# A change to a kernel

A Trainium2 kernel in raw Bass. Each change is traced through the code before it is run; then its result is given, and at the end why.

## The inputs

From the reference program:

~~~python
D_MODEL = 1024
BATCH = 1
SEQ = 512
DEPTH = 1
CHUNK = 64
N_META = 16
EPS = 1e-6
D_MIX = D_MODEL
M_HEADS = 4
M_HEAD_DIM = (D_MIX // 2) // M_HEADS
M_WIDTH = M_HEADS * M_HEAD_DIM
CONV_W = 4
F_HEADS = 8
F_HEAD_DIM = (D_MIX - M_WIDTH) // F_HEADS
F_WIDTH = F_HEADS * F_HEAD_DIM
Q_BLOCK = 128
PROJ_SIZES = (M_WIDTH, M_WIDTH, M_WIDTH, M_WIDTH, M_HEADS, M_HEADS, F_WIDTH, F_WIDTH, F_WIDTH, F_HEADS)
PROJ_DIM = 4 * M_WIDTH + 2 * M_HEADS + 3 * F_WIDTH + F_HEADS
PEER_HEADS = 8
N_KEYS = 128
N_EXPERTS = N_KEYS * N_KEYS
PEER_TOPK = 16
PEER_QDIM = 256
PEER_HALF = PEER_QDIM // 2
PEER_TOKEN_BLOCK = 128
D_FF = 2816
FOURIER_GROUPS = 8
FOURIER_GROUP_DIM = 64
D_FOURIER = FOURIER_GROUPS * FOURIER_GROUP_DIM
D_SCONV = 512
SCONV_WIDTH = 3
DN_HEADS = 4
DN_HEAD_DIM = 128
D_DN = DN_HEADS * DN_HEAD_DIM
DN_CONV_WIDTH = 3
N_BRANCH = 3
PROJ_SIZES_2 = (D_FOURIER, 3 * D_SCONV, 3 * D_DN, D_DN, 2 * DN_HEADS, 2 * DN_HEADS, N_BRANCH * D_MODEL)
def setup_inputs(seed=0):
    out = dict(first_inputs(seed))
    for name, value in second_inputs(seed + 1).items():
        if name != "x":
            out[name + "_2"] = value
    return out
def setup_inputs(seed=0):
    import zlib
    import numpy as np
    out = dict(_drawn_inputs(seed))
    spreads = {}
    factors = {'b_igate': 8.0,
     'm_out_norm': 4.64,
     'f_q_norm': 8.0,
     'f_k_norm': 8.0,
     'norm_ffn': 5.503,
     'dn_norm_2': 4.165}
    for name, (base, spread) in spreads.items():
        noise = np.random.default_rng([zlib.crc32(name.encode()), seed]).standard_normal(out[name].shape)
        drawn = base * np.exp(spread * noise) if base else spread * noise
        out[name] = __import__('jax').numpy.asarray(drawn.astype(out[name].dtype))
    for name, factor in factors.items():
        out[name] = (out[name] * factor).astype(out[name].dtype)
    return out
~~~

## The kernel

This version passes the check below. Parts that the changes do not touch are left out, as marked.

~~~python
from contextlib import ExitStack
import numpy as np
import concourse.bass as bass
from concourse import mybir
ALU = mybir.AluOpType
ACT = mybir.ActivationFunctionType
AX = mybir.AxisListType
F32 = mybir.dt.float32
F32R = mybir.dt.float32r
U32 = mybir.dt.uint32
P = 128
D = 1024
META = 16
T = 512
L = T + META
HL = L // 2
DC = D // P
EPS = 1e-6
NEG = -1e30
TB = [(META + b * P, P) for b in range(T // P)] + [(0, META)]
MH, FH, FD = 4, 8, 64
PH, NK, TOPK = 8, 128, 16
FF = 2816
FT = FF // P
# ... lines 25 to 31 stand in the diff
SLOT = 12 * P
WIDE = 512
LINE = 64
ROW = 9 * LINE
def const_tables():
    i = np.arange(P)
    f = np.float32
    c = {}
    c["ident"] = np.eye(P)
    c["ones"] = np.ones((P, P))
    j = np.arange(2 * 16)
    c["pick_pair"] = (j[None, :] == 14 + i[:, None] // FD)
    c["pick_eight"] = np.tile((np.arange(56)[None, :] // 8 == 3), (P, 1))
    c["pick_all"] = np.tile(j[None, :] == 15, (P, 1))
    c["below"] = np.where(i[None, :] >= i[:, None], 0.0, NEG)
    c["above"] = np.where(i[None, :] <= i[:, None], 0.0, NEG)
    c["strict_f"] = np.where(i[None, :] < i[:, None], 0.0, -NEG)
    c["strict_b"] = np.where(i[None, :] > i[:, None], 0.0, -NEG)
    c["sub"] = (i[:, None] // SUB != i[None, :] // SUB)
    c["iota"] = np.tile(i[None, :], (P, 1))
    def sel(rows, cols, pairs, v):
        m = np.zeros((P, cols))
        for r, q in pairs:
            m[r, q] = v
        return m
    c["sel_i"] = sel(16, 4, [(h, h) for h in range(4)], 1)
    c["sel_nf"] = sel(16, 4, [(4 + h, h) for h in range(4)], -1)
    c["bc_nm"] = np.concatenate([sel(4, P, [(h, slice(None))], -1) for h in range(4)], 1)
    c["spread_all"] = np.zeros((P, 8 * P))
    c["spread_all"][SPREAD_AT:SPREAD_AT + 8] = np.repeat(np.eye(8), P, 1)
    c["hot"] = sel(P, 8, [(64 * (1 - h % 2) + 8 + h, h) for h in range(8)], -1)
    c["bc_g"] = np.concatenate([sel(16, P, [(8 + h, slice(None))], 1) for h in range(8)], 1)
    c["bc_g"][SPREAD_AT:SPREAD_AT + 16] = np.repeat(np.eye(16), FD, 1)
    c["sel_gf"] = sel(16, 8, [(8 + h, h) for h in range(4)], 1)
    c["sel_gb"] = sel(16, 8, [(8 + h, h) for h in range(4, 8)], 1)
    c["sel_beta"] = sel(16, 8, [(h, h) for h in range(8)], 1)
    g = np.arange(64)
    w = 2 * np.pi * np.outer(g, g) / 64
    z = np.zeros((64, 64))
    c["dft_c"] = np.block([[np.cos(w), z], [z, np.cos(w)]]) / 8.0
    c["dft_s"] = np.block([[np.sin(w), z], [z, np.sin(w)]]) / 8.0
    return {k: np.ascontiguousarray(v, dtype=f) for k, v in c.items()}
CONST_COLS = {}
_at = 0
for _k, _n in [("ident", P), ("ones", P), ("pick_pair", 32), ("pick_all", 32), ("pick_eight", 56), ("below", P), ("above", P), ("strict_f", P),
               ("strict_b", P), ("sub", P), ("iota", P), ("sel_i", 4), ("sel_nf", 4), ("bc_nm", 4 * P),
               ("hot", 8), ("spread_all", 8 * P), ("bc_g", 8 * P), ("sel_gf", 8), ("sel_gb", 8),
               ("sel_beta", 8), ("dft_c", P), ("dft_s", P)]:
    CONST_COLS[_k] = (_at, _n)
    _at += _n
NCONST = _at
PARAM_COLS = {}
_at = 0
for _k, _n in [("norm_mix", 8), ("norm_ffn", 8), ("gains2", 48), ("conv1", 32), ("m_out", 4), ("fq", 2),
               ("fk", 2), ("bias1", 1), ("sconv", 12), ("dnconv", 36), ("alog", 1), ("dt", 1), ("dn", 1)]:
    PARAM_COLS[_k] = (_at, _n)
    _at += _n
NPARAM = _at
class Steps:
    def __init__(self, sem, names, looped=False):
        self.sem, self.names, self.looped = sem, list(names), looped
        self.index = {n: i for i, n in enumerate(self.names)}
        assert len(self.index) == len(self.names)
    def at(self, eng, name, turn=0):
        v = turn * len(self.names) + (self.index[name] + (1 if self.looped else 0))
        if not isinstance(v, int) or v > 0:
            eng.wait_ge(self.sem, v)
    def done(self, ins):
        ins.then_inc(self.sem, 1)
class Env:
    pass
def stream(e, sp, name, nxt):
    w, n = e.w[name], e.w[name].shape[0]
    cols = w.shape[2]
    g0 = e.base[name]
    def load(it, j):
        sp.wait_ge(e.lo_done, it * SLOTS + (g0 + j - SLOTS + 1))
        sp.dma_start(e.ring[:, (g0 + j) % SLOTS, 0:cols],
                     w[it * SLOTS + j]).then_inc(e.slot_full[(g0 + j) % SLOTS], 16)
    groups = n // SLOTS - 1
# ... lines 112 to 188 left out
class Queries:
    N = 2 * PH
    def __init__(self, nc, e, nxt, out, w, third, unit, keys, q, val, idx, rest):
# ... lines 192 to 195 left out
        self.unit, self.meta_in = unit, e.sem("meta2")
# ... lines 197 to 214 left out
    def first_unit(self, act):
        e, k = self.e, self.w.base + self.N
        act.wait_ge(e.slot_full[k % SLOTS], 16 * (k // SLOTS + 1))
        self.nc.scalar.activation(self.unit, e.ring[:, k % SLOTS, 0:D], ACT.Copy).then_inc(e.hi_done, 1)
# ... lines 219 to 224 left out
    def pe(self, pe):
# ... lines 226 to 249 left out
        keep_warm(self.nc, e, 7, 8)
# ... lines 251 to 343 left out
def phase_peer(nc, e, nxt, x, wt, spare, val, idx, idxf, k, tb, mb, own):
# ... lines 345 to 376 left out
    def pe_program(pe):
# ... lines 378 to 402 left out
        def mix(it, g, first=False, last=False):
# ... lines 404 to 441 left out
        keep_warm(nc, e, 2, 10)
# ... lines 443 to 786 left out
def keep_warm(nc, e, bank, n):
    for _ in range(n):
        nc.tensor.matmul(e.ps[:, bank, 0:P], e.c["ident"], e.c["ident"])
# ... lines 790 to 793 left out
class Close:
# ... lines 795 to 823 left out
    def pe_total(self, pe):
# ... lines 825 to 833 left out
        keep_warm(self.nc, e, self.bank + 1, 3)
        pe.wait_ge(self.by_act, DC)
        folded_sum(e.sq[:, (DC - 1) % 2], False).then_inc(self.total, 1)
        keep_warm(self.nc, e, self.bank + 1, 5)
# ... lines 838 to 849 left out
        step, free = len(self.tk.parts), 4 // len(self.tk.parts)
# ... lines 851 to 897 left out
class Ffn:
# ... lines 899 to 937 left out
    def pe(self, pe):
        nc, e, tk = self.nc, self.e, self.tk
        pe.sem_inc(self.taken, SLOTS)
        keep_warm(nc, e, 0, 12)
# ... lines 942 to 1062 left out
        self.eng, self.sem, self.n = eng, sem, 0
# ... lines 1064 to 1070 left out
class Mixer:
# ... lines 1072 to 1089 left out
        self.folded, self.one, self.one_out = e.sem("mx_folded"), e.sem("mx_one"), e.sem("mx_one_out")
        self.two, self.odd_out, self.spectrum = e.sem("mx_two"), e.sem("mx_odd_out"), e.sem("mx_spectrum")
# ... lines 1092 to 1108 left out
    def pe(self, pe):
        nc, e, b = self.nc, self.e, self.b
        M = nc.tensor.matmul
        at = slice(SPREAD_AT, SPREAD_AT + 16)
# ... lines 1113 to 1162 left out
        keep_warm(nc, e, 0, 12)
        for n, (w, k) in enumerate(self.tiles):
            p, before = self.bank(n)
            tk = KEPT if self.kept(n) else EVERY
            w.wait(pe, 0, k)
            if before is not None:
                pe.wait_ge(self.taken, before + 1)
# ... lines 1170 to 1192 left out
        p, before = self.bank(len(self.tiles))
        pe.wait_ge(self.taken, before + 1)
        keep_warm(nc, e, 2 * p, 6)
# ... lines 1196 to 1198 left out
        at = slice(SPREAD_AT, SPREAD_AT + 16)
# ... lines 1200 to 1286 left out
        at = slice(SPREAD_AT, SPREAD_AT + 16)
        r, cut = e.r1, KEPT.cols
        step, tap = Tally(dve, self.sconv_step), Tally(dve, self.tap)
# ... lines 1290 to 1434 left out
class Inner:
# ... lines 1436 to 1466 left out
    def pe(self, pe):
        nc, e, g, st = self.nc, self.e, self.g, self.st
        M = nc.tensor.matmul
        at = slice(SPREAD_AT, SPREAD_AT + 16)
# ... lines 1471 to 1509 left out
        for n in range(self.N):
            p, before = self.bank(n)
            self.w.wait(pe, 0, n)
            if before is not None:
                pe.wait_ge(self.taken, before + 1)
# ... lines 1515 to 1535 left out
        at, cut = slice(SPREAD_AT, SPREAD_AT + 16), KEPT.cols
# ... lines 1537 to 1587 left out
        at, cut, r = slice(SPREAD_AT, SPREAD_AT + 16), KEPT.cols, e.r1
# ... lines 1589 to 1688 left out
        hot, add = self.e.c["hot"], self.nc.gpsimd.tensor_scalar
# ... lines 1690 to 1693 left out
class Heads:
# ... lines 1695 to 1711 left out
    def orders(self):
# ... lines 1713 to 1722 left out
        first, behind = {3: ("back", 1), 4: ("back", 3)}, {2: ("back", 0), 3: ("back", 2)}
        for n in range(-1, last + 1):
            pe += [("scores", n + 1)] * (n + 1 < last) + ([first[n]] if n in first else [])
            pe += [("mix", self.pair(n - 1))] * (n > 0 and self.closes(n - 1)) + [("turn", n)] * (0 <= n < last)
            pe += [behind[n]] if n in behind else []
# ... lines 1728 to 1771 left out
        step, heads = (T if b else T // 2) if len(hs) == 2 else 2 * T, len(hs)
# ... lines 1773 to 1777 left out
    def pe(self, pe):
# ... lines 1779 to 1781 left out
        for step in self.pe_order:
# ... lines 1783 to 1803 left out
            elif what == "sum":
                h, b = step[1:]
                if b == 0:
                    self.after_act(pe, "guard")
                    keep_warm(nc, e, 3, 2)
# ... lines 1809 to 1832 left out
            elif what == "turn":
                n = step[1]
                hs, b, t0, _ = self.place(n)
                if n == 0:
                    self.after_act(pe, "rows", 2)
                    keep_warm(nc, e, 4, 4)
# ... lines 1839 to 1850 left out
            elif what == "mix":
# ... lines 1852 to 1856 left out
                if pair == 0:
                    keep_warm(nc, e, 6, 5)
# ... lines 1859 to 1877 left out
        for step in self.act_order:
# ... lines 1879 to 1937 left out
        for step in self.dve_order:
# ... lines 1939 to 2014 left out
class Out:
# ... lines 2016 to 2023 left out
    def pe(self, pe):
# ... lines 2025 to 2027 left out
        keep_warm(nc, e, 0, 7)
# ... lines 2029 to 2103 left out
class Rest:
# ... lines 2105 to 2118 left out
    def pe(self, pe):
        nc, e, b = self.nc, self.e, self.b
        keep_warm(nc, e, 4, 3)
# ... lines 2122 to 2127 left out
        keep_warm(nc, e, 4, 7)
# ... lines 2129 to 2203 left out
                low(n)
                dve.wait_ge(self.taken, n + 1)
                V.tensor_tensor(b.merged[:, n, cut], b.merged[:, n, cut], x, ALU.add).then_inc(self.merged, 1)
            else:
                V.tensor_copy(b.y[:, n - DC, cut], z).then_inc(self.taken, 1)
                low(n)
        self.close.dve_finish(dve)
    def low(self, eng, ops, i):
        b, cut = self.b, KEPT.cols
        eng.wait_ge(self.b_hi, 4 + i + 1)
        if i:
            eng.wait_ge(self.b_lo, 4 + i)
        ops.tensor_tensor(b.br2[1][:, i], self.e.sq[:, i, cut], b.br2[0][:, i].bitcast(F32),
                          ALU.subtract).then_inc(self.b_lo, 1)
    def pool(self, pool):
        b, cut = self.b, KEPT.cols
        for i in (0, 2):
            self.low(pool, self.nc.gpsimd, i)
        for n in range(DC):
            pool.wait_ge(self.m_hi, n + 1)
            self.nc.gpsimd.tensor_tensor(b.m[1][:, n], b.merged[:, n, cut], b.m[0][:, n].bitcast(F32),
                                         ALU.subtract).then_inc(self.m_lo, 1)
        self.close.pool_sums(pool)
class Chain:
    GROUPS = [("in",), ("args", "save"), ("exps",), ("x1", "eb"), ("tr1", "hold", "unit"), ("tre",), ("p2", "trf", "kd"),
              ("p2e",), ("p4",), ("p4e", "z2"), ("p8",), ("p8e", "z3"), ("p16",), ("p16e", "z4"), ("z5p",), ("z5", "z5a"),
              ("fw",), ("fwe", "zte"), ("f2",), ("f2e", "v1e"), ("v4",), ("v4e",), ("vn",), ("vne",), ("o",), ("oe",)]
    HEAD = [("in",), ("args",), ("exps",), ("x1",), ("fz",), ("tr1",), ("tre",), ("p2",), ("p2e", "kd"), ("p4",),
            ("p4e", "z2"), ("p8",), ("p8e", "z3"), ("z4p",), ("z4",), ("fw",), ("zte",), ("vn",), ("vne",), ("o",),
            ("oe",)]
    ON = {"PE": ("in", "tr1", "p2", "p4", "p8", "p16", "z4p", "z5p", "fw", "f2", "v4", "vn", "o"),
          "ACT": ("save", "exps", "eb", "tre", "p2e", "p4e", "p8e", "p16e", "z5a", "fwe", "f2e", "vne"),
          "POOL": ("trf", "unit")}
    def __init__(self, sem, d, p, start):
        self.sem, self.d, self.p = sem, d, p
        self.before, self.turn = {}, {}
        n = 0
        if d:
            self.before["zero", None], self.turn["zero", None], n = 0, start - 1, 1
        at = start
        for c in (range(len(CHUNKS)) if d == 0 else range(len(CHUNKS) - 1, 0, -1)):
            for group in (self.GROUPS if c else self.HEAD):
                group = [x for x in group if x != "save" or self.makes(c)]
                for name in group:
                    self.before[name, c], self.turn[name, c] = n, at
                n += len(group)
                at += 1 if c else 0.5
    def makes(self, c):
        return (c <= 2) == (self.d == 0)
    def wait(self, eng, name, c):
        if self.before[name, c]:
            eng.wait_ge(self.sem, self.before[name, c])
def turns(flows, engine):
    rest = sum(Chain.ON.values(), ())
    steps = [(f.turn[step], i, f, *step) for i, f in enumerate(flows) for step in f.before]
    steps = [s for s in steps if (s[3] in Chain.ON[engine] if engine in Chain.ON else s[3] not in rest)]
    return [s[2:] for s in sorted(steps, key=lambda s: s[:2])]
def phase_delta(nc, e, g, z, w, out, kept):
    flows = [Chain(e.sem(f"dl{d}{p}"), d, p, start) for d, p, start in FLOWS]
    c = e.c
    q, kk, v = z[:, 0:4], z[:, 4:8], z[:, 8:12]
    after, strict = [c["below"], c["above"]], [c["strict_f"], c["strict_b"]]
    pieces = e.ps.rearrange("p b (x h c) -> p b x h c", x=2, h=2)
    def place(f, j, rows, n):
        return pieces[0:rows, 2 * flows.index(f) + j // 2, j % 2, :, 0:n]
    def tiny(f, s):
        return place(f, s, P, SUB)
    def corner(x, i):
        return x[i * SUB:(i + 1) * SUB, :, i * SUB:(i + 1) * SUB]
    def both(f, m):
        return pieces[0:m, 2 * flows.index(f), :, :, 0:m]
    def chunk(n):
        t0, m = CHUNKS[n]
        return slice(t0, t0 + m), m
    def cut(x, m):
        return x[0:m, :, 0:m]
    with nc.Block() as block:
        @block.tensor
        def _(pe):
            M, TR = nc.tensor.matmul, nc.tensor.transpose
# ... lines 2284 to 2291 stand in the diff
                k = kk[:, pair, t]
                A, B, C, E = (place(f, j, m, m) for j in range(4))
                wide = place(f, 3, m, P)
                ident = c["ident"][0:m, 0:m]
                U, V = ([cut(x[:, i], m) for i in range(2)] for x in (b.u, b.v))
                zz, zt, D = cut(b.zz if n else b.z, m), cut(b.et, m), V[1]
                c3 = b.c
                def prod(dst, lhsT, rhs):
                    for h in range(2):
                        mm = M(dst[:, h], lhsT[:, h], rhs[:, h])
                    return mm
                def tiles(s, *terms):
                    for h in range(2):
                        for i in range(P // SUB):
                            at = slice(i * SUB, (i + 1) * SUB)
                            for j, (lhsT, rhs) in enumerate(terms):
                                mm = M(tiny(f, s)[at, h], lhsT(h, at), rhs(h, at), start=(j == 0),
                                       stop=(j == len(terms) - 1))
                    return mm
                def held(s):
                    return lambda h, at: c3[at, h, s]
                def first(x):
                    return lambda h, at: x[at, h, at]
                def unit(h, at):
                    return c["ident"][at, at]
                f.wait(pe, name, n)
                if name == "in":
                    row = halves(g.rows)[:, f.d, t]
                    for h in range(2):
                        i = 4 * f.d + 2 * f.p + h
                        mm = M(place(f, 0, P, m)[:, h], c["bc_g"][:, i * P:(i + 1) * P], row)
                    if n == 0 or f.makes(n):
                        mm = prod(C, k, k)
                    if n and f.makes(n):
                        mm = prod(E, k, q[:, pair, t])
                elif name == "tr1":
                    for h in range(2):
                        mm = TR(A[:, h], D[:, h], ident)
                    if n and f.makes(n):
                        for h in range(2):
                            TR(B[:, h], k[:, h], ident)
                            mm = TR(C[:, h], v[:, 2 * f.p + h, t], ident)
                elif name == "p2":
                    if n:
                        tiles(0, (first(U[0]), first(D)))
                        mm = tiles(1, (first(D), first(U[0])))
                    else:
                        prod(A, U[0], D)
                        prod(B, D, U[0])
                        for h in range(2):
                            mm = TR(wide[:, h], k[:, h], c["ident"])
                elif name == "p4" and n:
                    tiles(0, (held(1), held(0)))
                    tiles(1, (held(0), held(1)))
                    mm = tiles(2, (held(1), held(2)))
                elif name == "p4":
                    prod(A, V[1], V[0])
                    prod(B, V[0], V[1])
                    mm = prod(C, V[1], zz)
                elif name == "p8" and n:
                    tiles(0, (held(1), held(0)))
                    tiles(1, (held(0), held(1)))
                    mm = tiles(2, (held(1), held(2)))
                elif name == "p8":
                    prod(A, V[0], V[1])
                    prod(C, V[1], zz)
                    for h in range(2):
                        mm = TR(wide[:, h], v[:, 2 * f.p + h, t], c["ident"])
                elif name == "p16":
                    tiles(1, (held(0), held(1)))
                    mm = tiles(2, (held(1), held(2)))
                elif name == "z5p":
                    mm = tiles(2, (unit, held(2)), (held(1), held(2)))
                elif name == "z4p":
                    mm = prod(C, V[0], zz)
                elif name == "fw":
                    if n:
                        prod(A, U[1], zz)
                        prod(B, zz, U[1])
                    for h in range(2):
                        mm = TR(C[:, h], zz[:, h], ident)
                elif name == "f2":
                    prod(A, U[1], U[0])
                    prod(C, U[0], zt)
                    mm = prod(wide, k, b.S)
                elif name == "v4":
                    mm = prod(C, V[0], zt)
                elif name == "vn":
                    mm = prod(place(f, 0, m, P), zt, (b.z if n else b.w)[0:m])
                elif name == "o":
                    o, up = place(f, 2, P, m), place(f, 3, P, P)
                    for h in range(2):
                        if n:
                            M(o[:, h], b.S[:, h], b.qd[:, h, 0:m], start=True, stop=False)
                            M(o[:, h], b.w[0:m, h], b.at[0:m, h, 0:m], start=False, stop=True)
                        mm = M(up[:, h], b.kd[0:m, h], b.w[0:m, h])
                mm.then_inc(f.sem, 1)
        @block.scalar
        def _(act):
            A_ = nc.scalar.activation
            for f, name, n in turns(flows, "ACT"):
                b = w[f.d, f.p]
                t, m = chunk(n)
                A, AB = place(f, 0, m, m), both(f, m)
                U, V = b.u[0:m, :, :, 0:m], b.v[0:m, :, :, 0:m]
                f.wait(act, name, n)
                if name == "exps":
                    A_(cut(b.et, m), U[:, 0], ACT.Exp)
                    ins = A_(V[:, 0], U[:, 1], ACT.Exp, scale=-1.0)
                elif name == "eb":
                    ins = A_(b.eb[:, :, 0:m], place(f, 0, P, m), ACT.Exp)
                elif name == "save":
                    ins = A_(kept[f.p, n][0], pieces[:, 2 * flows.index(f) + 1], ACT.Copy)
                elif name == "tre":
                    ins = A_(U[:, 0], A, ACT.Copy)
                    if n and f.makes(n):
                        A_(kept[f.p, n][1][:, 0], place(f, 1, P, P), ACT.Copy)
                        ins = A_(kept[f.p, n][1][:, 1], place(f, 2, P, P), ACT.Copy)
                elif name == "fwe":
                    ins = A_(U, AB, ACT.Copy)
                elif name in ("p2e", "p4e", "p8e") and n:
                    ins = A_(b.c[:, :, 0:2].rearrange("p h s c -> p s h c"), both(f, P)[..., 0:SUB], ACT.Copy)
                elif name == "z5a":
                    for i in (0, 1):
                        ins = A_(corner(b.zz, i), tiny(f, 2)[i * SUB:(i + 1) * SUB], ACT.Copy)
                elif name == "p16e":
                    ins = A_(b.c[:, :, 1], tiny(f, 1), ACT.Copy)
                elif name in ("p2e", "p4e"):
                    ins = A_(V, AB, ACT.Copy)
                elif name in ("p8e", "f2e"):
                    ins = A_(V[:, 0], A, ACT.Copy)
                elif name == "vne":
                    ins = A_(b.w[0:m], place(f, 0, m, P), ACT.Copy)
                ins.then_inc(f.sem, 1)
# ... lines 2426 to 2434 stand in the diff
                        ins = nc.gpsimd.tensor_tensor(b.c[at, :, 2], corner(b.v[:, 1], i),
                                                      c["ident"][at, at].unsqueeze(1).broadcast_to([SUB, 2, SUB]), ALU.add)
                else:
                    ins = nc.gpsimd.tensor_tensor(b.u[:, 1], b.u[:, 0], c["sub"].unsqueeze(1).broadcast_to([P, 2, P]),
                                                  ALU.mult)
                ins.then_inc(f.sem, 1)
        @block.vector
        def _(dve):
            V_ = nc.vector
            TT, STT = V_.tensor_tensor, V_.scalar_tensor_tensor
            order = turns(flows, "DVE")
            written = {}
            for f, name, n in order:
                b = w[f.d, f.p]
                f.wait(dve, name, n)
                if name == "zero":
                    V_.memset(b.zz, 0.0)
                    V_.memset(b.S, 0.0).then_inc(f.sem, 1)
                    continue
                t, m = chunk(n)
                pair = slice(2 * f.p, 2 * f.p + 2)
                edge = 0 if f.d else m - 1
                A, C, E, wide = place(f, 0, m, m), place(f, 2, m, m), place(f, 3, m, m), place(f, 3, m, P)
                U, V = b.u[0:m, :, :, 0:m], b.v[0:m, :, :, 0:m]
                zz, zt = cut(b.z, m), cut(b.et, m)
                col = 8 * n + 4 * f.d + 2 * f.p
                def mask(x):
                    return x[0:m, 0:m].unsqueeze(1).broadcast_to([m, 2, m])
                def over(x):
                    return x.unsqueeze(2).broadcast_to([m, 2, P])
                if name == "args":
                    for i, x in enumerate((after, strict)):
                        for h in range(2):
                            ins = STT(out=U[:, i, h], in0=A[:, h], scalar=g.gcol[0:m, col + h:col + h + 1],
                                      in1=x[f.d][0:m, 0:m], op0=ALU.subtract, op1=ALU.add)
                elif name == "x1":
                    if n and not f.makes(n):
                        other = flows[[(x.d, x.p) for x in flows].index((1 - f.d, f.p))]
                        dve.wait_ge(other.sem, other.before["p2", n])
                    for h in range(2):
                        ins = STT(out=V[:, 1, h], in0=kept[f.p, n][0][:, 0, h] if n else C[:, h], scalar=g.nbcol[0:m, col + h:col + h + 1],
                                  in1=V[:, 0, h], op0=ALU.mult, op1=ALU.mult)
                elif name == "fz":
                    V_.memset(b.zz, 0.0)
                    ins = TT(zz, V[:, 1], mask(c["ident"]), ALU.add)
                elif name == "hold":
                    TT(b.at, kept[f.p, n][0][:, 1], zt, ALU.mult)
                    ins = TT(b.qd[:, :, 0:m], q[:, pair, t], b.eb[:, :, 0:m], ALU.mult)
                elif name == "kd" and n:
                    TT(b.kd, kept[f.p, n][1][:, 0], over(b.et[:, :, edge]), ALU.mult)
                    ins = TT(b.w, kept[f.p, n][1][:, 1], over(g.bcol[:, col:col + 2]), ALU.mult)
                elif name == "kd":
                    ins = TT(b.kd[0:m], wide, over(b.et[0:m, :, edge]), ALU.mult)
                elif name == "z5":
                    for i in (2, 3):
                        ins = V_.tensor_copy(corner(b.zz, i), tiny(f, 2)[i * SUB:(i + 1) * SUB])
                elif name in ("z2", "z3", "z4") and n:
                    ins = TT(b.c[:, :, 2], b.c[:, :, 2], tiny(f, 2), ALU.add)
                elif name in ("z2", "z4"):
                    ins = TT(zz, zz, C, ALU.add)
                elif name == "z3":
                    TT(zz, zz, C, ALU.add)
                    ins = TT(b.w[0:m], wide, over(g.bcol[0:m, col:col + 2]), ALU.mult)
                elif name == "zte":
                    ins = V_.tensor_copy(zt, C)
                elif name == "v1e":
                    TT(zt, zt, C, ALU.add)
                    for h in range(2):
                        ins = STT(out=b.z[0:m, h], in0=wide[:, h], scalar=g.nbe[0:m, col + h:col + h + 1],
                                  in1=b.w[0:m, h], op0=ALU.mult, op1=ALU.add)
                elif name == "v4e":
                    ins = TT(zt, zt, C, ALU.add)
                elif name == "oe" and n == 0:
                    ins = V_.tensor_copy(b.S, place(f, 3, P, P))
                elif name == "oe":
                    if (f.p, n) in written:
                        dve.wait_ge(*written[f.p, n])
                        TT(out[:, pair, t], out[:, pair, t], place(f, 2, P, m), ALU.add)
                    else:
                        V_.tensor_copy(out[:, pair, t], place(f, 2, P, m))
                        written[f.p, n] = (f.sem, f.before["oe", n] + 1)
# ... lines 2516 to 2525 left out
    def __init__(self, region, at=0):
# ... lines 2527 to 2554 left out
        e.sem = sem
# ... lines 2556 to 2563 left out
        e.eps, e.one, e.zero, e.eps4, e.spare = (misc[:, i:i + 1] for i in (0, 1, 2, 4, 5))
# ... lines 2565 to 2574 left out
        at = 0
# ... lines 2576 to 2737 left out
        for at, p in parts:
# ... lines 2739 to 2803 left out
~~~

## The check

Each version is built for the chip and then run in the instruction-level simulator with its race detector on. The run must end, and the outputs must be finite and agree with the reference within bounds. A version can fail by a data race, a semaphore race, a deadlock, NaN or inf, wrong values, a read of memory that it has not written, or a refusal by the build. The simulator fills memory that was never written with NaN and refuses most reads of bytes that still belong to an earlier tile. The race detector takes semaphore waits and drains, with what follows from them, as order. Queue order serves between TensorE's matmuls and transposes, except in the row-tile case below; on another engine it does not order a compute instruction's write after an earlier compute instruction's read, whatever the distance. It also counts as data races, when nothing orders them, two engines on one PSUM bank and 32-partition quadrant, reads included; two matmuls from different row tiles of one tiling mode into one bank and quadrant; and two Pool instructions in which different Q7 cores both read or both write the same 16 partitions, the cores being counted from each operand's start partition. A wait on an engine's compute instruction covers its earlier compute instructions. Most reads of SBUF or PSUM bytes last written under another tensor's name are refused, padding included.

## Change 1, to the kernel above

~~~diff
--- before.py
+++ after.py
@@ -25,7 +25,7 @@
 DH = 4
 CHUNKS = [(0, META)] + [(META + i * P, P) for i in range(T // P)]
 NCH = len(CHUNKS)
-FLOWS = [(0, 0, 8), (0, 1, 3), (1, 0, 0), (1, 1, 6)]
+FLOWS = [(0, 0, 3), (0, 1, 3), (1, 0, 0), (1, 1, 0)]
 SUB = 32
 SPREAD_AT = 32
 SLOTS = 4
@@ -2284,8 +2284,6 @@
             for step, (f, name, n) in enumerate(turns(flows, "PE")):
                 if step == 2:
                     keep_warm(nc, e, 0, 10)
-                elif 2 < step < 7:
-                    keep_warm(nc, e, 0, 3)
                 b = w[f.d, f.p]
                 t, m = chunk(n)
                 pair = slice(2 * f.p, 2 * f.p + 2)
@@ -2426,9 +2424,13 @@
             A_(e.spare, e.one, ACT.Sqrt)
         @block.gpsimd
         def _(pool):
+            behind = None
             for f, name, n in turns(flows, "POOL"):
                 b = w[f.d, f.p]
                 f.wait(pool, name, n)
+                if behind:
+                    pool.wait_ge(*behind)
+                behind = f.sem, f.before[{"unit": "tre", "trf": "p2e"}[name], n]
                 if name == "unit":
                     for i in range(P // SUB):
                         at = slice(i * SUB, (i + 1) * SUB)
~~~

### Trace

**Step 1. The hunks.**
- `FLOWS`: (0,0) moves from start 8 to 3 and (1,1) from 6 to 0. (0,1) stays at 3 and (1,0) at 0. Flow indices stay, so flow i keeps PSUM banks 2i and 2i+1. Only the merge order on each engine moves.
- PE program: the bursts of 3 warming matmuls into bank 0 at steps 3 to 6 go. The burst of 10 at step 2 stays.
- Pool program: each step also waits on `behind`, the flow semaphore of the previous Pool step, at `before["tre", n]` or `before["p2e", n]`.

**Step 2. Turn numbers.** HEAD has 21 groups of 0.5 turn, GROUPS has 26 of 1.
- Both d=0 flows: chunk 0 at 3, chunk 1 at 13.5, 2 at 39.5, 3 at 65.5, 4 at 91.5.
- Both d=1 flows: `zero` at -1, chunk 4 at 0, 3 at 26, 2 at 52, 1 at 78.

No flow issues its own steps out of turn. `sorted` on (turn, i) settles ties between flows, and members of one group sit on different engines.

**Step 3. Is bank 0 still free for the remaining warm matmuls?** PE steps are now 0: flow 2 `in` (0), 1: flow 3 `in` (0), 2: flow 0 `in` (3), 3: flow 1 `in` (3), 4: flow 2 `tr1` (4). The burst precedes flow 0's first matmul, and readers of bank 0 wait for that matmul's increment. The first is `args`, at `before` = 1. Both writers are TensorE, where MATMULs complete in program order, and the warm matmul spans all 128 rows, so it is not a small row tile. Keeping the removed bursts would have hit bank 0 after `in`, while DVE reads it; `-                elif 2 < step < 7:` takes them away together with their hazard.

**Step 4. Do cross-flow waits still point backwards?** `x1` waits for `other.before["p2", n]`, satisfied once the other flow's `tre` is done.
- d=1, n=2: x1 at 55, other's tre at 44.5.
- d=1, n=1: x1 at 81, tre at 18.5.
- d=0, n=3: x1 at 68.5, tre at 31.
- d=0, n=4: x1 at 94.5, tre at 5.

All are earlier. The threshold covers `save` and both `tre` copies, so each `kept[f.p, n]` read by `x1`, `hold` and `kd` has its bytes. For makers, `save` stands one group before `exps` and two before `x1`. Whether `kept` or `out` alias other storage is in lines left out.

**Step 5. Output accumulation.** For chunk 1, oe runs at 38.5 (d=0) then 103 (d=1). Chunk 2: 64.5 then 77. Chunk 3: 51 (d=1) then 90.5. Chunk 4: 25 then 116.5. The Python dictionary is filled in DVE issue order, so the later one always finds `written` and takes `dve.wait_ge(*written[f.p, n])`. The copy and the add on one location are therefore ordered.

**Step 6. Can the Pool wait name a missing key or a value met by other increments?** HEAD contains neither `unit` nor `trf`, so n is at least 1, where `tre` and `p2e` exist. For flow 2, n=4: zero 1, in 2, args and save 4, exps 5, x1 and eb 7, then tr1, hold and unit reach 10 = `before["tre", 4]`. `tre` itself starts only at 10, so 10 cannot be reached without `unit`. Likewise `p2e` is 14: tre 11, plus p2, trf and kd.

**Step 7. Does that wait close a cycle?** Order is flow 2 unit (4), flow 3 unit (4), flow 2 trf (6), flow 3 trf (6). Flow 3's unit now needs flow 2's `tr1` and `hold` of turn 4. Those need only groups of turns below 4 and queue predecessors of turn at most 4 on PE and DVE, none of which needs a Pool step of turn 4. In general non-Pool steps of turn t need turns below t, and Pool steps need at most turn t. The middle case, flow 0 and 1 units at 17.5, is the same. The last trf at 97.5 needs units at 95.5. There is no cycle.

**Step 8. Q7 cores.** `unit` on partitions 32 to 63 starts at partition 32, so cores 0 and 1 do it; `trf` starts at 0 and uses cores 2 and 3 there. Flow 2's `trf` follows flow 3's `unit`, on different semaphores, and its own chain covers only flow 2's unit. The GPSIMD reference says consecutive Pool instructions are no barrier between cores. `pool.wait_ge(*behind)` waits for flow 3's unit, whose increment sits on the last of its four pieces. The four pieces touch disjoint partitions. The reverse pair, trf followed by the other flow's unit, is covered likewise.

**Step 9. Per-flow buffers and banks.** `w[f.d, f.p]` and `place(f, ...)` are separate per flow, and a flow's chain orders its groups. Two flows on equal turns share no bank, so the closer overlap adds no PSUM collision. The `zero` memsets (DVE, turn -1) set each d=1 semaphore to 1 before `in` may pass.

**Step 10. Weighing.** No fault was found. The riskiest new overlap is `trf` of one flow against `unit` of its twin on Pool, closed by `pool.wait_ge(*behind)`. The residual risk is aliasing in unseen storage. The forecast is a pass.

Verdict before the run: it passes the check (chance of passing: 88 in 100).

### Result

The version passed the check.

## Why change 1 passed

A near version failed with a data race:

~~~text
RaceCondition: Serialization hazard (Pool instruction with Q7 core 0 reading SBUF partitions 32-47 then Pool instruction with Q7 core 2 reading SBUF partitions 32-47): the earlier instruction is Pool instruction #432 and engine Pool is only synchronized with Pool instructions through #430 when the current instruction issues; two Q7 cores both reading, or both writing, the same 16 SBUF partitions at the same time can corrupt data and hang the Pool engine (seen on trn2 hardware). Make the Pool engine wait for the earlier instruction's completion before it issues the current one.
Earlier instruction:
[cut]
~~~

From that version to this one:

~~~diff
--- before.py
+++ after.py
@@ -2425,7 +2425,11 @@
         @block.gpsimd
         def _(pool):
+            behind = None
             for f, name, n in turns(flows, "POOL"):
                 b = w[f.d, f.p]
                 f.wait(pool, name, n)
+                if behind:
+                    pool.wait_ge(*behind)
+                behind = f.sem, f.before[{"unit": "tre", "trf": "p2e"}[name], n]
                 if name == "unit":
                     for i in range(P // SUB):
~~~

The weak point is the Pool queue once two flows share a start. With `FLOWS` at 0 and 0, flows 2 and 3 give Pool the order unit (4), unit (4), trf (6), trf (6). In `unit`, the piece with `at` 32 to 63 starts at partition 32, so core 0 reads partitions 32-47. `trf` starts at 0, so core 2 reads them. That is the message's pair.

Flow 2's `trf` waits on flow 2's semaphore at 11, which covers only flow 2's `unit`. Nothing there covers flow 3's `unit`. The likely reading is that #430 ends flow 2's unit and #432 is flow 3's second piece; the message does not name flows. The check counts the cores from each operand's start partition, and the message gives the rule that two cores must not both read the same 16 partitions at the same time. The GPSIMD page adds that consecutive Pool instructions are no barrier.

`pool.wait_ge(*behind)` waits on the previous step's own semaphore, at a value (`before["tre", n]`, or `before["p2e", n]`) that cannot be reached without that step. The near version differs only by these lines. In the first kernel, starts 0 and 6 put unit and trf at 4, 6, 10, 12, so no foreign `unit` stood before that `trf`; the ordering across flows there came through other engines' waits, likely.

The trace in hindsight. The forecast was right. Step 8 decided it: it named cores 0 and 1 for the piece starting at 32, cores 2 and 3 for `trf`, and the missing cover for flow 3's `unit`. The near version's message confirms that hazard.

Recounted: 21 and 26 groups, starts 13.5, 39.5, 65.5 and 91.5, thresholds 10 and 14, and the `oe` turns of step 5 all agree.

Step 4 left aliasing of `kept` and `out` to left-out lines; the pass settles that doubt for the check only. The pass also bears out step 7's finding of no cycle and step 3's finding that bank 0 is still free for the burst of 10. Behaviour on a chip was not run.

To carry over. When a retiming interleaves independent chains on the Pool queue, list the Pool instructions, adjacent or not, whose operands start at different partitions, count the Q7 cores from each start, and where different cores both read or both write the same 16 partitions, require a wait or an explicit drain that covers the earlier one's completion, even where both only read.
